# A change to a kernel

A Trainium2 kernel in Tile for eight cores. Each change is traced through the code before it is run; then its result is given, and at the end why.

## The inputs

From the reference program:

~~~python
D_MODEL = 1024
BATCH = 1
SEQ = 4096
DEPTH = 1
N_META = 16
LRU_WIDTH = 1024
LRU_HEADS = 8
LRU_BLOCK = LRU_WIDTH // LRU_HEADS
CONV_WIDTH = 4
LRU_C = 8.0
RET_HEADS = 8
RET_QK_DIM = 64
RET_V_DIM = 128
RET_QK_WIDTH = RET_HEADS * RET_QK_DIM
RET_WIDTH = RET_HEADS * RET_V_DIM
CHUNK = 128
ROPE_BASE = 10000.0
MIX_WIDTH = LRU_WIDTH + RET_WIDTH
SPLIT_SIZES = (LRU_WIDTH, LRU_WIDTH, RET_QK_WIDTH, RET_QK_WIDTH, RET_WIDTH, RET_WIDTH)
IN_WIDTH = sum(SPLIT_SIZES)
EPS = 1e-6
kernel_name = 'hymba_style_rglru_retention_hybrid'
_first_inputs = setup_float32
_narrow_inputs = setup_float32
~~~

The reference program's inputs, by name, type and shape, before any split over the cores:

~~~text
x: bfloat16 [1, 4096, 1024]
meta_tokens: bfloat16 [16, 1024]
norm_gain: bfloat16 [1, 1024]
w_in: bfloat16 [1, 1024, 5120]
conv_w: bfloat16 [1, 4, 1024]
conv_b: bfloat16 [1, 1024]
w_rg: bfloat16 [1, 8, 128, 128]
b_rg: bfloat16 [1, 1024]
w_ig: bfloat16 [1, 8, 128, 128]
b_ig: bfloat16 [1, 1024]
lru_lambda: bfloat16 [1, 1024]
ret_norm_gain: bfloat16 [1, 1024]
w_out: bfloat16 [1, 2048, 1024]
final_norm_gain: bfloat16 [1024]
~~~

## The kernel

This version passes the check below. Parts that the changes do not touch are left out, as marked.

~~~python
import numpy as np
import ml_dtypes
import concourse.bass as bass
import concourse.tile as tile
from concourse import mybir
from concourse.kernels.custom_comms.operand import get_peer_info
from concourse.libnrt import PhysicalAddress, logical_to_physical_core_id
F32 = mybir.dt.float32
BF = mybir.dt.bfloat16
ACT = mybir.ActivationFunctionType
ALU = mybir.AluOpType
GROUPS = [list(range(8))]
NT = 528
PRE = 16
EPS = 1e-6
SET_EXP = "exp_and_others"
SET_LN = "natural_log_exp_and_others"
SET_SQRT = "sqrt_and_others"
SET_SILU = "silu_and_others"
C_LX, C_LG, C_Q, C_K, C_V, C_RG = 0, 1024, 2048, 2560, 3072, 4096
def input_shard_spec():
    return {}
def _tables():
    h = np.arange(8, dtype=np.float64)
    logg = np.log1p(-np.exp2(-5.0 - h))
    p = np.arange(128)
# ... lines 27 to 41 stand in the diff
    for r in range(8):
        pos = (512 * r + np.arange(NT)).astype(np.float32)
        ang = (pos[:, None] * inv[None, :]).astype(np.float32).astype(np.float64)
        f = p % 32
        sgn = np.where((p % 64) < 32, -1.0, 1.0)
# ... lines 47 to 72 stand in the diff
    return PhysicalAddress.from_phys(
        logical_to_physical_core_id(base, arm.node_id_4), node_id=arm.node_id_4
    )
def kernel(tc: tile.TileContext, ins: dict, outs: list) -> None:
    nc = tc.nc
    PE, DVE, SC, PL, SP = nc.tensor, nc.vector, nc.scalar, nc.gpsimd, nc.sync
    out = outs[0]
    x, meta, w_in, w_out = ins["x"], ins["meta_tokens"], ins["w_in"], ins["w_out"]
    tb, tcs, tf = _tables()
    d_cb = nc.inline_tensor(tb, name="tab_b")
    d_cs = nc.inline_tensor(tcs, name="tab_cs")
    d_cf = nc.inline_tensor(tf, name="tab_f")
    from contextlib import ExitStack
    with ExitStack() as es:
        cst = es.enter_context(tc.sbuf_pool(name="cst", bufs=1))
        wp = es.enter_context(tc.sbuf_pool(name="wp", bufs=6))
        big = es.enter_context(tc.sbuf_pool(name="big", bufs=1))
        drp = es.enter_context(tc.tile_pool(name="drp", bufs=1, space=bass.MemoryType.DRAM))
        ps1 = es.enter_context(ExitStack())
        psA = ps1.enter_context(tc.psum_pool(name="psA", bufs=2))
# ... lines 93 to 125 stand in the diff
                    in_=x[0, bass.ds(pid * 512 + c * 128, n * 128), :].rearrange("(c p) d -> p c d", p=128),
                )
            load_x(0, 1)
            load_x(1, 1)
# ... lines 130 to 148 stand in the diff
            for e in range(2):
                for hf in range(2):
                    t = wp.tile([128, 8, 512], BF, name=f"wo{e}{hf}", tag="w")
                    SP.dma_start(
                        out=t[:],
                        in_=w_out[0, e * 1024 : (e + 1) * 1024, hf * 512 : (hf + 1) * 512].rearrange(
                            "(k p) c -> p k c", p=128
                        ),
# ... lines 157 to 164 stand in the diff
            ss = st.tile([128, 5], F32, name="ss")
            rs = st.tile([128, 5], F32, name="rs")
            def sumsq(c, eng):
                src, n = (xs[:, c], 128) if c < 4 else (xpre[:], 16)
                junk = st.tile([128, 1024], BF, name=f"junk{eng}")
                if eng == 0:
                    SC.activation(junk[:n], src, ACT.Square, accum_out=ss[:n, c : c + 1])
                else:
                    DVE.scalar_tensor_tensor(
                        junk[:n], src, 1.0, src, ALU.mult, ALU.mult, accum_out=ss[:n, c : c + 1]
                    )
            def rstd(c0, c1, n):
                SC.activation(rs[:n, c0:c1], ss[:n, c0:c1], ACT.Ln, scale=1.0 / 1024, bias=EPS)
                SC.activation(rs[:n, c0:c1], rs[:n, c0:c1], ACT.Exp, scale=-0.5)
            def norm_t(c):
                src, n = (xs[:, c], 128) if c < 4 else (xpre[:], 16)
                xn = st.tile([128, 1024], BF, name="xn", tag="xn", bufs=2)
                DVE.tensor_scalar(xn[:n], src, rs[:n, c : c + 1], None, ALU.mult)
# ... lines 183 to 188 stand in the diff
                    uT[:, 0:nk, c0 : c0 + n],
                    tp[:, 0:nk, 0:n],
                    gain[:, 0:nk].unsqueeze(2).to_broadcast([128, nk, n]),
                    ALU.mult,
                )
                for k in range(nk, 8):
                    SC.activation(uT[:, k, c0 : c0 + n], tp[:, k, 0:n], ACT.Copy, scale=gain[:, k : k + 1])
            with tc.manual_schedule(engines={mybir.EngineType.Activation}):
# ... lines 197 to 204 stand in the diff
                DVE.scalar_tensor_tensor(xpre[:], mt[:], flg[:16], xpre[:], ALU.mult, ALU.add)
                norm_t(0)
                norm_t(1)
                sumsq(3, 1)
                sumsq(4, 0)
                rstd(2, 4, 128)
                rstd(4, 5, 16)
# ... lines 212 to 218 stand in the diff
                al, e1, ln1, w1 = [sp1[:, n, :] for n in range(4)]
                DVE.tensor_scalar(al, lam, -1.0, None, ALU.mult)
                DVE.tensor_tensor(al, al, lam, ALU.max)
                SC.activation(e1, al, ACT.Exp, scale=-1.0)
                SC.activation(ln1, e1, ACT.Ln, bias=1.0)
                DVE.tensor_scalar(w1, e1, 1.0, -1.0, ALU.add, ALU.add)
                DVE.tensor_scalar(w1, w1, 1e-30, None, ALU.add)
                DVE.tensor_scalar(ln1, ln1, 1e-30, None, ALU.add)
                DVE.reciprocal(w1, w1)
                DVE.tensor_tensor(ln1, ln1, w1, ALU.mult)
                DVE.tensor_tensor(ln1, ln1, e1, ALU.mult)
                DVE.tensor_scalar(al, lam, -1.0, 0.0, ALU.mult, ALU.max)
                DVE.tensor_tensor(ln1, ln1, al, ALU.add)
# ... lines 232 to 263 stand in the diff
                return t.rearrange("p (a n) -> p a n", a=2)
            def proj2(w, j):
                ps = psA.tile([128, 2, 512], F32, name="ps2", tag="A")
                for k in range(8):
                    for a in range(2):
                        PE.matmul(
                            ps[:, a, 0:264],
                            w[:, k, j * 128 : (j + 1) * 128],
                            uT[:, k, a * 264 : (a + 1) * 264],
                            start=k == 0,
                            stop=k == 7,
                        )
                return ps[:, :, 0:264]
            def lru_front(j):
                ps = proj2(w_lx[j // 4], j % 4)
# ... lines 279 to 291 stand in the diff
                    ps = psA.tile([128, 2, 512], F32, name="ps2", tag="A")
                    for a in range(2):
                        PE.matmul(
                            ps[:, a, 0:264],
                            wg[:, g, j, :],
                            xc[j][:, a * 264 : (a + 1) * 264],
                            start=True,
                            stop=True,
                        )
                    gp.append(ps[:, :, 0:264])
                tr = lp.tile([128, NT], F32, name="tr", tag="tr", bufs=2)
                SC.activation(
                    half2(tr[:]), gp[0], ACT.Tanh, bias=hb[:, 0, j : j + 1], scale=0.5, accum_out=sums[:, j : j + 1]
                )
                SC.activation(half2(ti[j][:]), gp[1], ACT.Tanh, bias=hb[:, 1, j : j + 1], scale=0.5)
                SC.activation(a_t[j][:], tr[:], ACT.Exp, bias=nc4[:, j : j + 1], scale=nc4[:, j : j + 1])
                a2 = lp.tile([128, NT], F32, name="asq", tag="asq", bufs=2)
                PL.tensor_tensor(a2[:], a_t[j][:], a_t[j][:], ALU.mult)
                tl = lp.tile([128, NT], F32, name="tl", tag="tl", bufs=2)
                SC.activation(tl[:], tr[:], ACT.Tanh, bias=c4[:, j : j + 1], scale=c4[:, j : j + 1])
                DVE.tensor_reduce(spre[:, j : j + 1], tr[:, 0:PRE], mybir.AxisListType.X, ALU.add)
                DVE.scalar_tensor_tensor(b2[j][:], a2[:], 1.0, tl[:], ALU.add, ALU.mult)
                DVE.scalar_tensor_tensor(ti[j][:], ti[j][:], 1.0, xc[j][:], ALU.add, ALU.mult)
                PL.tensor_scalar(ti[j][:, 0:PRE], ti[j][:, 0:PRE], flg, None, ALU.mult)
            def rope(t, c0, n):
                for b in range(4):
                    s = b ^ 1
# ... lines 319 to 327 stand in the diff
            def v_proj(c):
                for a in range(2):
                    ps = psB.tile([128, 512], F32, name="psv1", tag="B")
                    for k in range(8):
                        PE.matmul(
                            ps[:],
                            uT[:, k, PRE + c * 128 : PRE + (c + 1) * 128],
                            w_v[a][:, k, :],
                            start=k == 0,
                            stop=k == 7,
                        )
                    SC.activation(vv[c][:, a * 512 : (a + 1) * 512], ps[:], ACT.Copy)
            def v_meta():
                psm = psB.tile([128, 8, 16], F32, name="psm", tag="B")
                for h in range(8):
                    for k in range(8):
                        PE.matmul(
                            psm[:, h, :],
                            w_v[h // 4][:, k, (h % 4) * 128 : (h % 4 + 1) * 128],
                            uT[:, k, 0:PRE],
# ... lines 348 to 350 left out
                vmT = lp.tile([128, 8, 16], BF, name="vmT")
                DVE.tensor_copy(vmT[:], psm[:])
                psv = psB.tile([16, 8, 128], BF, name="psv", tag="B")
                for h in range(8):
                    PE.transpose(psv[:, h, :], vmT[:, h, :], ident[:])
                SC.activation(vm[:], psv[:].rearrange("p h e -> p (h e)"), ACT.Copy)
            def k_tok(c):
                n = 128 if c < 4 else 16
                c0 = PRE + c * 128 if c < 4 else 0
                pk = psB.tile([128, 4, 128], BF, name="pk", tag="B")
# ... lines 361 to 537 stand in the diff
                        pS[:, hh, j, :],
                        kT[hh * 64 : hh * 64 + 64, j, PRE + c * 128 : PRE + (c + 1) * 128],
                        qT[hh * 64 : hh * 64 + 64, j, c * 128 : (c + 1) * 128],
                        start=True,
                        stop=True,
                    )
# ... lines 544 to 554 stand in the diff
                        pO[:, hh, j, :],
                        sm[:, hh, j, :],
                        vv[c][:, h * 128 : (h + 1) * 128],
                        start=j == 0,
                        stop=False,
                        skip_group_check=True,
                    )
                for h in range(8):
                    j, hh = h // 2, h % 2
# ... lines 564 to 570 stand in the diff
                    )
                bs = op.tile([128, 8, 6], F32, name="bs")
                mv = op.tile([128, 8, 2], F32, name="mv")
                rsd = op.tile([128, 2, 8], F32, name="rsd")
                for h in range(8):
# ... lines 576 to 582 stand in the diff
                for h in range(8):
                    if h % 4:
                        SC.activation(
                            on[:, h, :],
                            pO[:, h % 2, h // 2, :],
                            ACT.Identity,
                            scale=rsd[:, 0, h : h + 1],
                            bias=rsd[:, 1, h : h + 1],
                        )
                    else:
                        DVE.tensor_scalar(
                            on[:, h, :],
                            pO[:, h % 2, h // 2, :],
                            rsd[:, 0, h : h + 1],
                            rsd[:, 1, h : h + 1],
                            ALU.mult,
                            ALU.add,
# ... lines 600 to 626 stand in the diff
                        PE.matmul(
# ... lines 628 to 634 stand in the diff
                SC.activation(sq[:, 3:4], sq[:, 3:4], ACT.Exp, scale=-0.5)
                for a in range(2):
                    DVE.scalar_tensor_tensor(of[:, a], hr[:, a], sq[:, 3:4], fg2[:, a], ALU.mult, ALU.mult)
                send(c, of)
            def send(c, of):
                rows = out[0].rearrange("(r n p) f -> r n p f", r=8, n=4)[:, c]
                for arm in tc.SwitchCoreId([mybir.EngineType.Pool, mybir.EngineType.SP], n=256):
                    rank = arm.logical % 8
                    if rank:
                        peer = get_peer_info(arm.pa, _peer0(arm))
                        cc.remote_dma(
                            gath[c][rank],
                            of[:].rearrange("p a n -> p (a n)"),
                            remote_sem=cc.sems[c],
                            pid=peer.peer_pid,
                            routing_id=peer.peer_routing_id,
                            dma_engine_mask=_first8(peer.peer_dma_mask),
                        )
                    else:
                        cc.wait_entry_barrier(synchronizes=[gath[c][:]])
# ... lines 655 to 680 stand in the diff
~~~

## The check

Each version is built for the chip and then run in the instruction-level simulator with its race detector on. The run must end, and the outputs must be finite and agree with the reference within bounds. A version can fail by a data race, a semaphore race, a deadlock, NaN or inf, wrong values, a read of memory that it has not written, or a refusal by the build. The simulator fills memory that was never written with NaN and refuses most reads of bytes that still belong to an earlier tile. Tile gives a tile its slot at its first write; tiles of one tag take their slots in the order in which the code first writes them, while other ready work may be reordered; a deadlock over slots is found when the kernel is built.

## Change 1, to the kernel above

~~~diff
--- before.py
+++ after.py
@@ -27,15 +27,11 @@
     i = np.arange(128, dtype=np.float64)
     head_pj = 2 * np.arange(4)[None, :] + (p[:, None] >= 64)
     ident = np.eye(128)
-    mask = np.where(
-        i[None, None, :] >= i[:, None, None],
-        (np.exp(-(i[:, None] + 1.0) * logg[None, :]) / 8.0)[:, :, None],
-        0.0,
-    )
-    kappa = np.exp((i[None, None, :] + 1.0) * logg[head_pj][:, :, None])
-    cb = np.concatenate(
-        [ident, mask.reshape(128, -1), kappa.reshape(128, -1)], axis=1
-    ).astype(ml_dtypes.bfloat16)
+    n4 = np.arange(4, dtype=np.float64)
+    lg_ = logg[None, None, :]
+    kin = np.exp(-(i[:, None, None] + 1.0 + 128.0 * (n4[None, :, None] - 2.0)) * lg_) / 8.0
+    mask = np.where(i[None, None, None, :] >= i[:, None, None, None], kin[:, :, :, None], 0.0)
+    cb = np.concatenate([ident, mask.reshape(128, -1)], axis=1).astype(ml_dtypes.bfloat16)
     half = 32
     inv = (np.float32(10000.0) ** (-np.arange(half, dtype=np.float32) / half)).astype(np.float32)
     cs = np.zeros((8, 128, 2, NT), np.float32)
@@ -47,26 +43,27 @@
         cs[r, :, 0, :] = np.cos(ang).T[f]
         cs[r, :, 1, :] = np.sin(ang).T[f] * sgn[:, None]
     cs = cs.astype(ml_dtypes.bfloat16)
-    vdec = np.exp((127.0 - i)[:, None] * logg[None, :]) / 8.0
-    g128 = np.exp(128.0 * logg)[head_pj]
-    cf = np.zeros((8, 128, 71), np.float32)
+    kdec = np.exp((255.0 - i[:, None, None] - 128.0 * n4[None, :, None]) * lg_) / 8.0
+    scl = np.exp((i[:, None, None] + 1.0 + 128.0 * (n4[None, :, None] - 2.0)) * lg_)
+    epsk = EPS / scl**2
+    cf = np.zeros((8, 128, 123), np.float32)
     for r in range(8):
         w = np.zeros((128, 4, 7))
         for j in range(7):
             if j < r:
-                w[:, :, j] = np.exp(512.0 * (r - 1 - j) * logg)[head_pj]
-        cf[r, :, 0:8] = vdec
-        cf[r, :, 8:12] = g128
-        cf[r, :, 12:40] = w.reshape(128, 28)
+                w[:, :, j] = np.exp(512.0 * (r - j) * logg)[head_pj]
+        cf[r, :, 0:32] = kdec.reshape(128, 32)
+        cf[r, :, 32:60] = w.reshape(128, 28)
         m = (np.arange(7) < r).astype(np.float32)
-        cf[r, :, 40:47] = m * (np.arange(7) > 0)
-        cf[r, :, 47:54] = (1 - m) * (np.arange(7) > 0)
-        cf[r, :, 54:61] = m
+        cf[r, :, 60:67] = m * (np.arange(7) > 0)
+        cf[r, :, 67:74] = (1 - m) * (np.arange(7) > 0)
+        cf[r, :, 74:81] = m
         f = 1.0 if r == 0 else 0.0
-        cf[r, :, 61] = f
-        cf[r, :, 62] = 1 - f
-        dec = np.exp((15.0 - np.arange(16))[:, None] * logg[None, :]) / 8.0 * f
-        cf[r, :16, 63:71] = dec
+        cf[r, :, 81] = f
+        cf[r, :, 82] = 1 - f
+        dec = np.exp((271.0 - np.arange(16))[:, None] * logg[None, :]) / 8.0 * f
+        cf[r, :16, 83:91] = dec
+        cf[r, :, 91:123] = epsk.reshape(128, 32)
     return cb, cs, cf
 def _peer0(arm):
     base = arm.logical - arm.logical % 8
@@ -93,33 +90,38 @@
         psB = ps1.enter_context(tc.psum_pool(name="psB", bufs=4))
         pid = SP.partition_id()
         SC.preload_act_table_set(SET_LN)
-        cb = cst.tile([128, 1024 + 512], BF, name="cb")
+        cb = cst.tile([128, 4096], BF, name="cb")
         ident = cst.tile([128, 128], BF, name="ident")
-        maskb = cb[:, 0:1024].rearrange("p (h c) -> p h c", h=8)
-        kap = cb[:, 1024:1536].rearrange("p (j c) -> p j c", j=4)
+        maskb = cb[:].rearrange("p (n j a c) -> p n a j c", n=4, j=4, a=2)
         cs = cst.tile([128, 2, NT], BF, name="cs")
-        cf = cst.tile([128, 71], F32, name="cf")
-        vdec, g128 = cf[:, 0:8], cf[:, 8:12]
-        wR = cf[:, 12:40].rearrange("p (j r) -> p j r", j=4)
-        mA, nA, mH = cf[:, 40:47], cf[:, 47:54], cf[:, 54:61]
-        flg, nflg = cf[:, 61:62], cf[:, 62:63]
-        mdec = cf[:16, 63:71]
+        cf = cst.tile([128, 123], F32, name="cf")
+        kdec = cf[:, 0:32].rearrange("p (n h) -> p n h", n=4)
+        wU = cf[:, 32:60]
+        mA, nA, mH = cf[:, 60:67], cf[:, 67:74], cf[:, 74:81]
+        flg, nflg = cf[:, 81:82], cf[:, 82:83]
+        mdec = cf[:16, 83:91]
+        epsk = cf[:, 91:123].rearrange("p (n h) -> p n h", n=4)
+        xs = big.tile([128, 4, 1024], BF, name="xs")
+        fg = cst.tile([128, 1024], BF, name="fg")
+        wd = big.tile([128, 28, 128], BF, name="wd")
         with tc.sbuf_pool(name="st", bufs=1) as st:
             warm = st.tile([128, 512], BF, name="warm")
             DVE.memset(warm[:], 0.0)
             wps = psB.tile([128, 512], F32, name="wps", tag="B")
-            for n in range(12):
+            for n in range(16):
                 PE.matmul(wps[:], warm[:, 0:128], warm[:], start=True, stop=True)
-            vrow = st.tile([80, 128], BF, name="vrow")
-            xs = st.tile([128, 4, 1024], BF, name="xs")
+            vrowA = st.tile([56, 128], BF, name="vrowA")
+            vrowB = st.tile([24, 128], BF, name="vrowB")
             xp = st.tile([16, 1024], BF, name="xp")
             mt = st.tile([16, 1024], BF, name="mt")
             SC.dma_start(out=ident[:], in_=d_cb[:, 0:128])
-            SC.dma_start(out=mt[:], in_=meta[:, :])
-            for n, nm in enumerate(["norm_gain", "conv_b", "b_rg", "b_ig", "lru_lambda", "ret_norm_gain"]):
-                PL.dma_start(out=vrow[n * 8 : n * 8 + 8, :], in_=ins[nm][0, :].rearrange("(t c) -> t c", c=128))
-            PL.dma_start(out=vrow[48:80, :], in_=ins["conv_w"][0].rearrange("k (t c) -> (k t) c", c=128))
-            PL.dma_start(out=cb[:], in_=d_cb[:, 128:1664])
+            for n, nm in enumerate(["norm_gain", "conv_b", "lru_lambda"]):
+                SC.dma_start(out=vrowA[n * 8 : n * 8 + 8, :], in_=ins[nm][0, :].rearrange("(t c) -> t c", c=128))
+            SC.dma_start(out=vrowA[24:56, :], in_=ins["conv_w"][0].rearrange("k (t c) -> (k t) c", c=128))
+            PL.dma_start(out=mt[:], in_=meta[:, :])
+            for n, nm in enumerate(["b_rg", "b_ig", "ret_norm_gain"]):
+                PL.dma_start(out=vrowB[n * 8 : n * 8 + 8, :], in_=ins[nm][0, :].rearrange("(t c) -> t c", c=128))
+            PL.dma_start(out=fg[:], in_=ins["final_norm_gain"][:].unsqueeze(0).to_broadcast([128, 1024]))
             def load_x(c, n):
                 SP.dma_start(
                     out=xs[:, c : c + n, :],
@@ -130,19 +132,25 @@
             SP.dma_start(out=cf[:], in_=d_cf[bass.ds(pid, 1), :, :].rearrange("o p f -> p (o f)"))
             SP.dma_start(out=xp[:], in_=x[0, bass.ds(((pid + 7) % 8) * 512 + 496, 16), :])
             load_x(2, 2)
-            def load_w(col, name):
+            def load_w(col, name, parts=1):
                 t = wp.tile([128, 8, 512], BF, name=name, tag="w")
-                SP.dma_start(out=t[:], in_=w_in[0, :, col : col + 512].rearrange("(k p) c -> p k c", p=128))
+                n = 512 // parts
+                for b in range(parts):
+                    SP.dma_start(
+                        out=t[:, :, b * n : (b + 1) * n],
+                        in_=w_in[0, :, col + b * n : col + (b + 1) * n].rearrange("(k p) c -> p k c", p=128),
+                    )
                 return t
-            w_lx = [load_w(C_LX, "wlx0")]
+            w_lx = [load_w(C_LX, "wlx0", 2)]
+            w_k = load_w(C_K, "wk")
             wg = big.tile([128, 2, 8, 128], BF, name="wg")
             SP.dma_start(out=wg[:, 0], in_=ins["w_rg"][0].rearrange("h i j -> i h j"))
             SP.dma_start(out=wg[:, 1], in_=ins["w_ig"][0].rearrange("h i j -> i h j"))
-            w_k = load_w(C_K, "wk")
             w_lx.append(load_w(C_LX + 512, "wlx1"))
             SP.dma_start(out=cs[:], in_=d_cs[bass.ds(pid, 1)].rearrange("o p a t -> p (o a) t"))
             w_v = [load_w(C_V + 512 * i, f"wv{i}") for i in range(2)]
             w_q = load_w(C_Q, "wq")
+            SP.dma_start(out=cb[:], in_=d_cb[:, 128:4224])
             w_lg = [load_w(C_LG + 512 * i, f"wlg{i}") for i in range(2)]
             w_rg = [load_w(C_RG + 512 * i, f"wrg{i}") for i in range(2)]
             w_o = []
@@ -157,8 +165,9 @@
                     )
                     w_o.append(t)
             vec = cst.tile([128, 10, 8], F32, name="vec")
-            gain, convb, brg, big_, lam, rgain = [vec[:, n, :] for n in range(6)]
-            cw = [vec[:, 6 + n, :] for n in range(4)]
+            gain, convb, lam = [vec[:, n, :] for n in range(3)]
+            cw = [vec[:, 3 + n, :] for n in range(4)]
+            rgain = vec[:, 9, :]
             hb = cst.tile([128, 2, 8], F32, name="hb")
             uT = big.tile([128, 8, NT], BF, name="uT")
             xpre = st.tile([16, 1024], BF, name="xpre")
@@ -183,6 +192,9 @@
                 tp = psB.tile([128, 8, 128], BF, name="tp", tag="B")
                 for k in range(8):
                     PE.transpose(tp[:, k, 0:n], xn[:n, k * 128 : (k + 1) * 128], ident[:n, :n])
+                if c < 3:
+                    for _ in range(3):
+                        PE.matmul(wps[:], warm[:, 0:128], warm[:], start=True, stop=True)
                 c0 = PRE + c * 128 if c < 4 else 0
                 nk = 5 if c < 4 else 8
                 DVE.tensor_tensor(
@@ -197,8 +209,8 @@
                 sumsq(0, 0)
                 sumsq(1, 1)
                 vps = psB.tile([128, 80], BF, name="vps", tag="B")
-                PE.transpose(vps[:], vrow[:], ident[:80, :80])
-                DVE.tensor_copy(vec[:].rearrange("p a t -> p (a t)"), vps[:])
+                PE.transpose(vps[:, 0:56], vrowA[:], ident[:56, :56])
+                DVE.tensor_copy(vec[:, 0:7, :].rearrange("p a t -> p (a t)"), vps[:, 0:56])
                 rstd(0, 2, 128)
                 sumsq(2, 0)
                 DVE.tensor_scalar(xpre[:], xp[:], nflg[:16], None, ALU.mult)
@@ -212,7 +224,12 @@
                 norm_t(4)
                 norm_t(2)
                 norm_t(3)
-                DVE.tensor_scalar(hb[:], vec[:, 2:4, :], 0.5, None, ALU.mult)
+                vps2 = psB.tile([128, 24], BF, name="vps2", tag="B")
+                PE.transpose(vps2[:], vrowB[:], ident[:24, :24])
+                DVE.tensor_copy(vec[:, 7:10, :].rearrange("p a t -> p (a t)"), vps2[:])
+                DVE.tensor_scalar(hb[:], vec[:, 7:9, :], 0.5, None, ALU.mult)
+                for i in range(28):
+                    PL.tensor_scalar(wd[:, i, :], ident[:], wU[:, i : i + 1], None, ALU.mult)
                 c4 = cst.tile([128, 8], F32, name="c4")
                 nc4 = cst.tile([128, 8], F32, name="nc4")
                 sp1 = st.tile([128, 4, 8], F32, name="sp1")
@@ -232,32 +249,29 @@
                 DVE.tensor_scalar(c4[:], ln1, 4.0, None, ALU.mult)
                 DVE.tensor_scalar(nc4[:], ln1, -4.0, None, ALU.mult)
                 SC.preload_act_table_set(SET_EXP)
-        hy = big.tile([128, 8, 512], BF, name="hy")
-        lg = big.tile([128, 8, 512], BF, name="lg")
-        rg = big.tile([128, 8, 512], BF, name="rg")
         kT = big.tile([128, 4, NT], BF, name="kT")
         qT = big.tile([128, 4, 512], BF, name="qT")
         vv = [big.tile([128, 1024], BF, name=f"v{c}") for c in range(4)]
         vm = big.tile([16, 1024], BF, name="vm")
         kt = [big.tile([128, 512], BF, name=f"kt{c}") for c in range(4)]
         ktm = big.tile([16, 512], BF, name="ktm")
-        KV = [big.tile([128, 4, 128], BF, name=f"kv{c}") for c in range(4)]
-        KVm = big.tile([128, 4, 128], F32, name="kvm")
+        Tc = [big.tile([128, 4, 128], BF, name=f"Tc{c}") for c in range(4)]
         Sall = big.tile([128, 8, 512], BF, name="Sall")
         Sloc = big.tile([128, 512], BF, name="Sloc")
-        Rf = [big.tile([128, 4, 128], F32, name=f"Rf{i}") for i in range(2)]
-        Rb = [big.tile([128, 4, 128], BF, name=f"Rb{c}") for c in range(4)]
+        Ub = [big.tile([128, 4, 128], BF, name=f"Ub{c}") for c in range(4)]
         Lall = big.tile([128, 8, 16], F32, name="Lall")
         Lloc = big.tile([128, 8, 2], F32, name="Lloc")
         hin = big.tile([128, 8], F32, name="hin")
         h15 = big.tile([128, 8], F32, name="h15")
+        lq = es.enter_context(tc.sbuf_pool(name="lq", bufs=1))
+        a_t = [lq.tile([128, NT], F32, name=f"at{j}") for j in range(8)]
+        ti = [lq.tile([128, NT], BF, name=f"ti{j}") for j in range(8)]
+        xc = [lq.tile([128, NT], BF, name=f"xc{j}") for j in range(8)]
+        b2 = [lq.tile([128, NT], BF, name=f"b2{j}") for j in range(8)]
+        hy = [t[:, 0:512] for t in xc]
+        lg = [t[:, 0:512] for t in b2]
         with tc.sbuf_pool(name="lru", bufs=1) as lp:
-            a_t = [lp.tile([128, NT], F32, name=f"at{j}") for j in range(8)]
-            xc = [lp.tile([128, NT], BF, name=f"xc{j}") for j in range(8)]
-            ti = [lp.tile([128, NT], BF, name=f"ti{j}") for j in range(8)]
-            b2 = [lp.tile([128, NT], BF, name=f"b2{j}") for j in range(8)]
             swp = lp.tile([128, 4, NT], BF, name="swp")
-            tmp = lp.tile([128, 4, NT], BF, name="tmp")
             sums = lp.tile([128, 8], F32, name="sums")
             spre = lp.tile([128, 8], F32, name="spre")
             def half2(t):
@@ -279,13 +293,16 @@
                 lx = lp.tile([128, 3 + NT], BF, name="lx", tag="lx", bufs=2)
                 DVE.memset(lx[:, 0:3], 0.0)
                 SC.activation(half2(lx[:, 3 : 3 + NT]), ps, ACT.Copy)
-                cv = lp.tile([128, NT], F32, name="cv", tag="cv", bufs=2)
+                cv = [lp.tile([128, NT], BF, name=f"cv{n}", bufs=2 if n == 3 else 1) for n in range(4)]
+                PL.tensor_scalar(cv[0][:], lx[:, 0:NT], cw[0][:, j : j + 1], None, ALU.mult)
                 DVE.tensor_scalar(
-                    cv[:], lx[:, 3 : 3 + NT], cw[3][:, j : j + 1], convb[:, j : j + 1], ALU.mult, ALU.add
-                )
-                for n, s in ((2, 2), (1, 1)):
-                    DVE.scalar_tensor_tensor(cv[:], lx[:, s : s + NT], cw[n][:, j : j + 1], cv[:], ALU.mult, ALU.add)
-                DVE.scalar_tensor_tensor(xc[j][:], lx[:, 0:NT], cw[0][:, j : j + 1], cv[:], ALU.mult, ALU.add)
+                    cv[3][:], lx[:, 3 : 3 + NT], cw[3][:, j : j + 1], convb[:, j : j + 1], ALU.mult, ALU.add
+                )
+                for n in (2, 1):
+                    DVE.tensor_scalar(cv[n][:], lx[:, n : n + NT], cw[n][:, j : j + 1], None, ALU.mult)
+                DVE.tensor_tensor(cv[3][:], cv[3][:], cv[2][:], ALU.add)
+                DVE.tensor_tensor(cv[1][:], cv[1][:], cv[0][:], ALU.add)
+                DVE.tensor_tensor(xc[j][:], cv[3][:], cv[1][:], ALU.add)
             def lru_gates(j):
                 gp = []
                 for g in range(2):
@@ -319,9 +336,9 @@
                     PL.dma_start(out=swp[b * 32 : b * 32 + 32, :, 0:n], in_=t[s * 32 : s * 32 + 32])
                 co = cs[:, 0:1, c0 : c0 + n].to_broadcast([128, 4, n])
                 si = cs[:, 1:2, c0 : c0 + n].to_broadcast([128, 4, n])
-                DVE.tensor_tensor(tmp[:, :, 0:n], t, co, ALU.mult)
+                DVE.tensor_tensor(t, t, co, ALU.mult)
                 DVE.tensor_tensor(swp[:, :, 0:n], swp[:, :, 0:n], si, ALU.mult)
-                DVE.tensor_tensor(t, tmp[:, :, 0:n], swp[:, :, 0:n], ALU.add)
+                DVE.tensor_tensor(t, t, swp[:, :, 0:n], ALU.add)
             def k_proj(j):
                 ps = proj2(w_k, j)
                 SC.activation(half2(kT[:, j, :]), ps, ACT.Copy)
@@ -361,177 +378,154 @@
                 for j in range(4):
                     PE.transpose(pk[:n, j, :], kT[:, j, c0 : c0 + n], ident[:])
                 dst = kt[c] if c < 4 else ktm
-                dec = vdec if c < 4 else mdec
+                dec = kdec[:, c, :] if c < 4 else mdec
                 DVE.tensor_tensor(
                     dst[:].rearrange("p (h d) -> p h d", h=8),
                     pk[:n].rearrange("p j (a d) -> p (j a) d", a=2),
                     dec.unsqueeze(2).to_broadcast([n, 8, 64]),
                     ALU.mult,
                 )
-            def kv_mm(kt_, v_):
+            def kv_all():
                 ps = psB.tile([128, 4, 128], F32, name="pkv", tag="B")
-                for j in range(4):
-                    for hh in range(2):
-                        h = 2 * j + hh
-                        PE.matmul(
-                            ps[hh * 64 : hh * 64 + 64, j, :],
-                            kt_[:, h * 64 : h * 64 + 64],
-                            v_[:, h * 128 : (h + 1) * 128],
-                            start=True,
-                            stop=True,
-                        )
-                return ps
+                for c in range(5):
+                    kt_, v_ = (ktm, vm) if c == 0 else (kt[c - 1], vv[c - 1])
+                    for j in range(4):
+                        for hh in range(2):
+                            h = 2 * j + hh
+                            PE.matmul(
+                                ps[hh * 64 : hh * 64 + 64, j, :],
+                                kt_[:, h * 64 : h * 64 + 64],
+                                v_[:, h * 128 : (h + 1) * 128],
+                                start=c == 0 and j == 0,
+                                stop=c == 4,
+                                skip_group_check=True,
+                            )
+                    if c < 4:
+                        SC.activation(Tc[c][:], ps[:], ACT.Copy)
+                    else:
+                        SC.activation(Sloc[:], ps[:].rearrange("p j e -> p (j e)"), ACT.Copy)
             def q_proj(j):
                 ps = psB.tile([128, 512], F32, name="psq", tag="B")
                 for k in range(8):
                     PE.matmul(ps[:], w_q[:, k, j * 128 : (j + 1) * 128], uT[:, k, PRE:NT], start=k == 0, stop=k == 7)
-                DVE.tensor_tensor(
-                    qT[:, j, :].rearrange("p (n c) -> p n c", n=4),
-                    ps[:].rearrange("p (n c) -> p n c", n=4),
-                    kap[:, j : j + 1, :].to_broadcast([128, 4, 128]),
-                    ALU.mult,
-                )
+                SC.activation(qT[:, j, :], ps[:], ACT.Copy)
+            def u_state():
+                ps = psB.tile([128, 4, 128], F32, name="pU", tag="B")
+                for j in range(4):
+                    for r in range(7):
+                        PE.matmul(
+                            ps[:, j, :],
+                            wd[:, j * 7 + r, :],
+                            Sall[:, r, j * 128 : (j + 1) * 128],
+                            start=j == 0 and r == 0,
+                            stop=r == 6,
+                            skip_group_check=True,
+                        )
+                for c in range(4):
+                    DVE.tensor_tensor(Ub[c][:], ps[:], Tc[c][:], ALU.add)
+            order = tc.manual_schedule(engines={mybir.EngineType.Activation})
+            order.__enter__()
             lru_front(0)
+            lru_front(1)
             k_proj(0)
             k_proj(1)
-            lru_front(1)
+            lru_front(2)
             k_proj(2)
             k_proj(3)
             rope(kT[:], 0, NT)
-            lru_front(2)
             lru_gates(0)
+            lru_front(3)
             v_proj(0)
-            lru_front(3)
             lru_gates(1)
+            lru_front(4)
             v_proj(1)
-            lru_front(4)
             lru_gates(2)
+            lru_front(5)
             v_proj(2)
-            lru_front(5)
             lru_gates(3)
+            lru_front(6)
             v_proj(3)
-            lru_front(6)
             lru_gates(4)
+            lru_front(7)
             v_meta()
             for c in range(5):
                 k_tok(c)
-            lru_front(7)
             lru_gates(5)
-            ps = kv_mm(ktm, vm)
-            SC.activation(KVm[:], ps[:], ACT.Copy)
-            cur = KVm
-            for c in range(4):
-                ps = kv_mm(kt[c], vv[c])
-                SC.activation(KV[c][:], ps[:], ACT.Copy)
-                nxt = Rf[c % 2] if c < 3 else None
-                for j in range(4):
-                    o = nxt[:, j, :] if nxt is not None else Sloc[:, j * 128 : (j + 1) * 128]
-                    DVE.scalar_tensor_tensor(o, cur[:, j, :], g128[:, j : j + 1], ps[:, j, :], ALU.mult, ALU.add)
-                cur = nxt
+            q_proj(0)
+            lru_gates(6)
+            kv_all()
             with tc.collective(replica_groups=GROUPS, shared_outs=[Sall[:]], sems=1) as cc:
                 inc = cc.remote_dma_broadcast_einops(Sall[:], Sloc[:], remote_sem=cc.sems[0], repeat="R p f -> S p R f")
                 cc.wait_inc(cc.sems[0], inc, acquire=[Sall[:]])
-            q_proj(0)
-            lru_gates(6)
             q_proj(1)
             lru_gates(7)
             q_proj(2)
             q_proj(3)
             rope(qT[:], PRE, 512)
+            DVE.tensor_tensor(sums[:], sums[:], spre[:], ALU.subtract)
+            DVE.scalar_tensor_tensor(sums[:], sums[:], 512.0, nc4[:], ALU.add, ALU.mult)
+            SC.activation(Lloc[:, :, 0], sums[:], ACT.Exp)
             SC.preload_act_table_set(SET_SQRT)
             for j in range(8):
                 SC.activation(b2[j][:], b2[j][:], ACT.Sqrt, scale=0.25)
                 DVE.tensor_tensor(ti[j][:], b2[j][:], ti[j][:], ALU.mult)
                 hs = lp.tile([128, NT], F32, name="hs", tag="tl", bufs=2)
                 DVE.tensor_tensor_scan(hs[:], a_t[j][:], ti[j][:], 0.0, ALU.mult, ALU.add)
-                DVE.tensor_copy(Lloc[:, j, 1:2], hs[:, NT - 1 : NT])
-                DVE.tensor_copy(h15[:, j : j + 1], hs[:, PRE - 1 : PRE])
-            DVE.tensor_tensor(sums[:], sums[:], spre[:], ALU.subtract)
-            DVE.scalar_tensor_tensor(sums[:], sums[:], 512.0, nc4[:], ALU.add, ALU.mult)
-            SC.preload_act_table_set(SET_EXP)
-            SC.activation(Lloc[:, :, 0], sums[:], ACT.Exp)
+                PL.tensor_copy(Lloc[:, j, 1:2], hs[:, NT - 1 : NT])
+                PL.tensor_copy(h15[:, j : j + 1], hs[:, PRE - 1 : PRE])
             with tc.collective(replica_groups=GROUPS, shared_outs=[Lall[:]], sems=1) as cc:
                 inc = cc.remote_dma_broadcast_einops(
                     Lall[:], Lloc[:].rearrange("p t a -> p (t a)"), remote_sem=cc.sems[0], repeat="R p f -> S p R f"
                 )
                 cc.wait_inc(cc.sems[0], inc, acquire=[Lall[:]])
-            SC.preload_act_table_set(SET_SILU)
-            for t, w2 in ((lg, w_lg), (rg, w_rg)):
-                for j in range(8):
-                    ps = psB.tile([128, 512], F32, name="psg", tag="B")
-                    for k in range(8):
-                        PE.matmul(
-                            ps[:],
-                            w2[j // 4][:, k, (j % 4) * 128 : (j % 4 + 1) * 128],
-                            uT[:, k, PRE:NT],
-                            start=k == 0,
-                            stop=k == 7,
-                        )
-                    SC.activation(t[:, j, :], ps[:], ACT.Silu)
-                    if t is rg:
-                        PL.tensor_scalar(t[:, j, :], t[:, j, :], rgain[:, j : j + 1], None, ALU.mult)
-            SC.preload_act_table_set(SET_LN)
-            for j in range(4):
-                for r in range(7):
-                    DVE.scalar_tensor_tensor(
-                        Rf[0][:, j, :],
-                        Sall[:, r, j * 128 : (j + 1) * 128],
-                        wR[:, j, r : r + 1],
-                        (KVm if r == 0 else Rf[0])[:, j, :],
-                        ALU.mult,
-                        ALU.add,
-                    )
-            d0 = lp.tile([128, 8, 7], F32, name="d0")
-            d1 = lp.tile([128, 8, 7], F32, name="d1")
-            Lv = Lall[:, 0:7, :].rearrange("p r (t a) -> p t r a", a=2)
-            def bc(v):
-                return v.unsqueeze(1).to_broadcast([128, 8, 7])
-            DVE.tensor_tensor(d0[:], Lv[:, :, :, 0], bc(mA), ALU.mult)
-            DVE.tensor_tensor(d0[:], d0[:], bc(nA), ALU.add)
-            DVE.tensor_tensor(d1[:], Lv[:, :, :, 1], bc(mH), ALU.mult)
-            d2 = lp.tile([128, 8, 7], F32, name="d2")
-            DVE.tensor_tensor_scan(
-                d2[:].rearrange("p t r -> p (t r)"),
-                d0[:].rearrange("p t r -> p (t r)"),
-                d1[:].rearrange("p t r -> p (t r)"),
-                0.0,
-                ALU.mult,
-                ALU.add,
-            )
-            DVE.tensor_tensor(hin[:], d2[:, :, 6], h15[:], ALU.add)
-            for j in range(8):
-                DVE.tensor_tensor_scan(
-                    hy[:, j, :], a_t[j][:, PRE:NT], ti[j][:, PRE:NT], hin[:, j : j + 1], ALU.mult, ALU.add
-                )
-                DVE.tensor_tensor(hy[:, j, :], hy[:, j, :], lg[:, j, :], ALU.mult)
-        for c in range(4):
-            SC.activation(Rb[c][:], Rf[c % 2][:], ACT.Copy)
-            if c < 3:
-                for j in range(4):
-                    DVE.scalar_tensor_tensor(
-                        Rf[(c + 1) % 2][:, j, :],
-                        Rf[c % 2][:, j, :],
-                        g128[:, j : j + 1],
-                        KV[c][:, j, :],
-                        ALU.mult,
-                        ALU.add,
-                    )
-        ps1.close()
+        SC.preload_act_table_set(SET_SILU)
+        def gate(t, w2, j):
+            ps = psB.tile([128, 512], F32, name="psg", tag="B")
+            for k in range(8):
+                PE.matmul(
+                    ps[:],
+                    w2[j // 4][:, k, (j % 4) * 128 : (j % 4 + 1) * 128],
+                    uT[:, k, PRE:NT],
+                    start=k == 0,
+                    stop=k == 7,
+                )
+            SC.activation(t[j], ps[:], ACT.Silu)
+            if t is not lg:
+                PL.tensor_scalar(t[j], t[j], rgain[:, j : j + 1], None, ALU.mult)
         gath = [drp.tile([8, 128, 1024], BF, name=f"gath{c}") for c in range(4)]
         with (
             tc.sbuf_pool(name="op", bufs=2) as op,
-            tc.psum_pool(name="psS", bufs=2) as psS,
-            tc.psum_pool(name="psP", bufs=3) as psP,
-            tc.psum_pool(name="psT", bufs=1) as psT,
             tc.collective(replica_groups=GROUPS, shared_outs=[g[:] for g in gath], sems=4) as cc,
         ):
-            fg = op.tile([128, 1024], BF, name="fg", bufs=1)
-            SC.dma_start(out=fg[:], in_=ins["final_norm_gain"][:].unsqueeze(0).to_broadcast([128, 1024]))
-            xr = op.tile([128, 4, 1024], BF, name="xr", bufs=1)
-            SP.dma_start(out=xr[:], in_=x[0, bass.ds(pid * 512, 512), :].rearrange("(c p) d -> p c d", p=128))
             on_, yr, pss = {}, {}, {}
+            rgt = op.tile([128, 8, 512], BF, name="rgt", bufs=1)
+            rg = [rgt[:, j, :] for j in range(8)]
+            def lru_tail():
+                d0 = op.tile([128, 8, 7], F32, name="d0")
+                d1 = op.tile([128, 8, 7], F32, name="d1")
+                Lv = Lall[:, 0:7, :].rearrange("p r (t a) -> p t r a", a=2)
+                def bc(v):
+                    return v.unsqueeze(1).to_broadcast([128, 8, 7])
+                DVE.tensor_tensor(d0[:], Lv[:, :, :, 0], bc(mA), ALU.mult)
+                DVE.tensor_tensor(d0[:], d0[:], bc(nA), ALU.add)
+                DVE.tensor_tensor(d1[:], Lv[:, :, :, 1], bc(mH), ALU.mult)
+                d2 = op.tile([128, 8, 7], F32, name="d2")
+                DVE.tensor_tensor_scan(
+                    d2[:].rearrange("p t r -> p (t r)"),
+                    d0[:].rearrange("p t r -> p (t r)"),
+                    d1[:].rearrange("p t r -> p (t r)"),
+                    0.0,
+                    ALU.mult,
+                    ALU.add,
+                )
+                DVE.tensor_tensor(hin[:], d2[:, :, 6], h15[:], ALU.add)
+                for j in range(8):
+                    DVE.tensor_tensor_scan(
+                        hy[j], a_t[j][:, PRE:NT], ti[j][:, PRE:NT], hin[:, j : j + 1], ALU.mult, ALU.add
+                    )
+                    (DVE if j % 2 else PL).tensor_tensor(hy[j], hy[j], lg[j], ALU.mult)
             def att_s(c):
-                pS = psS.tile([128, 2, 4, 128], F32, name="pS", tag="A")
+                pS = psA.tile([128, 2, 4, 128], F32, name="pS", tag="A")
                 for h in range(8):
                     j, hh = h // 2, h % 2
                     PE.matmul(
@@ -544,11 +538,11 @@
                 sm = op.tile([128, 2, 4, 128], BF, name="sm")
                 for hh in range(2):
                     DVE.tensor_tensor(
-                        sm[:, hh], pS[:, hh], maskb.rearrange("p (j a) c -> p a j c", a=2)[:, hh], ALU.mult
+                        sm[:, hh], pS[:, hh], maskb[:, c, hh], ALU.mult
                     )
                 return sm
             def att_o(c, sm):
-                pO = psS.tile([128, 2, 4, 128], F32, name="pO", tag="A")
+                pO = psA.tile([128, 2, 4, 128], F32, name="pO", tag="A")
                 for h in range(8):
                     j, hh = h // 2, h % 2
                     PE.matmul(
@@ -564,7 +558,7 @@
                     PE.matmul(
                         pO[:, hh, j, :],
                         qT[hh * 64 : hh * 64 + 64, j, c * 128 : (c + 1) * 128],
-                        Rb[c][hh * 64 : hh * 64 + 64, j, :],
+                        Ub[c][hh * 64 : hh * 64 + 64, j, :],
                         start=False,
                         stop=True,
                         skip_group_check=True,
@@ -576,7 +570,8 @@
                     DVE.bn_stats(bs[:, h, :], pO[:, h % 2, h // 2, :])
                 for h in range(8):
                     DVE.bn_aggr(mv[:, h, :], bs[:, h, :])
-                SC.activation(rsd[:, 0, :], mv[:, :, 1], ACT.Ln, bias=EPS)
+                DVE.tensor_tensor(rsd[:, 0, :], mv[:, :, 1], epsk[:, c, :], ALU.add)
+                SC.activation(rsd[:, 0, :], rsd[:, 0, :], ACT.Ln)
                 SC.activation(rsd[:, 0, :], rsd[:, 0, :], ACT.Exp, scale=-0.5)
                 DVE.scalar_tensor_tensor(rsd[:, 1, :], mv[:, :, 0], -1.0, rsd[:, 0, :], ALU.mult, ALU.mult)
                 on = op.tile([128, 8, 128], BF, name="on")
@@ -600,27 +595,27 @@
                         )
                 on_[c] = on
             def att_t(c):
-                pT = psT.tile([128, 8, 128], BF, name="pT")
+                pT = psB.tile([128, 8, 128], BF, name="pT", tag="B")
                 for h in range(8):
                     PE.transpose(pT[:, h, :], on_[c][:, h, :], ident[:])
                 y = op.tile([128, 8, 128], BF, name="yr")
-                DVE.tensor_tensor(y[:], pT[:], rg[:, :, c * 128 : (c + 1) * 128], ALU.mult)
+                DVE.tensor_tensor(y[:], pT[:], rgt[:, :, c * 128 : (c + 1) * 128], ALU.mult)
                 yr[c] = y
             def out_l(c):
                 pss[c] = []
                 for a in range(2):
-                    ps = psP.tile([128, 512], F32, name="psO")
+                    ps = psB.tile([128, 512], F32, name="psO", tag="B")
                     for e in range(8):
                         PE.matmul(
-                            ps[:], hy[:, e, c * 128 : (c + 1) * 128], w_o[a][:, e, :], start=e == 0, stop=False,
+                            ps[:], hy[e][:, c * 128 : (c + 1) * 128], w_o[a][:, e, :], start=e == 0, stop=False,
                             skip_group_check=True,
                         )
                     pss[c].append(ps)
             def out_r(c):
                 hr = op.tile([128, 2, 512], F32, name="hr")
-                oo = op.tile([128, 512], BF, name="oo")
+                oo = op.tile([128, 512], BF, name="oo", bufs=1)
                 sq = op.tile([128, 4], F32, name="sq")
-                of = op.tile([128, 2, 512], BF, name="of", bufs=4)
+                of = op.tile([128, 2, 512], BF, name="of", bufs=3)
                 fg2 = fg[:].rearrange("p (a n) -> p a n", a=2)
                 for a in range(2):
                     for e in range(8):
@@ -628,7 +623,7 @@
                             pss[c][a][:], yr[c][:, e, :], w_o[2 + a][:, e, :], start=False, stop=e == 7,
                             skip_group_check=True,
                         )
-                    DVE.tensor_tensor(hr[:, a], pss[c][a][:], xr[:, c, a * 512 : (a + 1) * 512], ALU.add)
+                    DVE.tensor_tensor(hr[:, a], pss[c][a][:], xs[:, c, a * 512 : (a + 1) * 512], ALU.add)
                     SC.activation(oo[:], hr[:, a], ACT.Square, accum_out=sq[:, a : a + 1])
                 DVE.tensor_tensor(sq[:, 2:3], sq[:, 0:1], sq[:, 1:2], ALU.add)
                 SC.activation(sq[:, 3:4], sq[:, 2:3], ACT.Ln, scale=1.0 / 1024, bias=EPS)
@@ -655,26 +650,39 @@
                         cc.wait_inc(cc.sems[c], 7 * 8, acquire=[gath[c][:]])
                         SP.dma_start(out=rows[0], in_=of[:].rearrange("p a n -> p (a n)"))
                         SP.dma_start(out=rows[1:8], in_=gath[c][1:8])
-            sm0 = att_s(0)
-            att_o(0, sm0)
-            sm1 = att_s(1)
+            sm = {}
+            for j in range(8):
+                gate(lg, w_lg, j)
+            u_state()
+            lru_tail()
+            for j in range(4):
+                gate(rg, w_rg, j)
+            sm[0] = att_s(0)
+            gate(rg, w_rg, 4)
+            gate(rg, w_rg, 5)
+            gate(rg, w_rg, 6)
+            gate(rg, w_rg, 7)
+            SC.preload_act_table_set(SET_LN)
+            att_o(0, sm[0])
+            sm[1] = att_s(1)
             out_l(0)
+            att_o(1, sm[1])
             att_t(0)
-            att_o(1, sm1)
             out_r(0)
-            sm2 = att_s(2)
+            sm[2] = att_s(2)
             out_l(1)
+            att_o(2, sm[2])
             att_t(1)
-            att_o(2, sm2)
             out_r(1)
-            sm3 = att_s(3)
+            sm[3] = att_s(3)
             out_l(2)
+            att_o(3, sm[3])
             att_t(2)
-            att_o(3, sm3)
             out_r(2)
             out_l(3)
             att_t(3)
             out_r(3)
+            order.__exit__(None, None, None)
 def _first8(mask):
     bits = [b for b in range(16) if mask >> b & 1][-8:]
     return sum(1 << b for b in bits)
~~~

### Trace

1. The diff, in order.
- Tables: `mask` gains a chunk axis, `kappa` goes, and `kdec`, `scl`, `epsk` arrive. `cb` is 128+4096 columns and `cf` is 123.
- Head: `cb`, `cf` views, `xs` moved to `big`, `fg` to `cst`, new `wd`. `vrow` is split into A (56 rows) and B (24 rows). Loads move between queues and `load_w` gains parts.
- `norm_t` adds three dummy matmuls into `wps` (tag "B"). `vps2` is added and `wd` is built on Pool.
- `lq` replaces part of `lp`. `hy` and `lg` alias `xc` and `b2`. The conv uses four bf16 `cv` tiles, and `rope` works in place.
- `kv_all` accumulates five groups in one bank, with `Tc`, `Sloc`, `u_state` and `Ub`.
- Manual Activation order covers the rest of the kernel. Exp for `Lloc` comes before Sqrt, and small copies move to Pool.
- psS/psP/psT go; psA/psB stay. `of` bufs=3, `oo` bufs=1, `xs` replaces `xr`, new issue order.

2. Retention algebra. Let t=128n+i. `kdec` is g^(255-t)/8. The meta row m has t=m-16, so 255-t=271-m, which is `dec`. `kin` is g^(255-s)/8. `scl` has exponent i+1+128(n-2)=t-255. The product scl·kin gives g^(t-s)/8 for a pair. Prior core j is at distance 512(r-j), and `w` is `np.exp(512.0 * (r - j) * logg)`. All three agree. `scl` is never applied: normalising with var+EPS/scl² equals normalising scl·o with EPS, and the mean scales alike. `epsk[:, c, :]` is [128,8] with tokens on partitions, as in `pO`. For head 0 (logg≈-0.0317) the extremes are about e^8.1, so `epsk` lies between 1e-13 and about 12, inside fp32. Closed.

3. Indices. `maskb` from "p (n j a c)" puts head 2j+a at [n,a,j], and `maskb[:, c, hh]` is [128,4,128] like `sm[:, hh]`. The `cf` ranges 0:32, 32:60, 60:67, 67:74, 74:81, 81, 82, 83:91, 91:123 are disjoint and the views match. `d_cb[:, 128:4224]` is 4096 wide.
`vrowA` holds gain, convb, lam, then 32 conv rows, so `vec` 0..6 with cw at 3+n. `vrowB` gives 7, 8, 9: `vec[:, 7:9, :]` is the two gate biases and 9 is `rgain`. Each is written before its first read. Closed.

4. Does `kv_all` keep its sums? `ps` is 4·128·4=2048 bytes, one bank. At c=0, j=0, hh=0 start clears the bank on partitions 0–63; hh=1 clears 64–127. For j=1..3 start is False on clear bits, so they overwrite. The Trainium skill's PSUM page says a matmul without first_mm overwrites where the bit is clear and adds where set, with clearing per bank and quadrant. At c=1 every bit is set, so everything adds. ACT copies before the next trip: Tc[0]=meta, Tc[1]=meta+chunk 0, Tc[3] adds chunk 2, Sloc after chunk 3. The PSUM page allows a synchronised read of a partial sum, and Tile orders the next matmul behind that read. Closed.

5. `u_state`: index j*7+r matches `w.reshape(128, 28)`. `wd` is a diagonal, so row p of Sall[r] is scaled by w[p]. start is only at j=0, r=0; the other j find clear bits. For r at or above the core's rank the weight is 0 against broadcast, finite data. `Ub[c]` takes one PSUM and one SBUF input on DVE, which is legal.

6. Slots of "B" in the opening. `wps` is held through `norm_t(2)`, while `vps`, tp0, tp1, tp4, tp2 come before its last matmul. Could tp4 need `wps`'s slot? Under strict rotation it would. Slots come from a free pool, however: `vps` is freed by the `DVE.tensor_copy(vec[:, 0:7, :]...` line and tp0 by its gain multiply, neither needing tp4. Three circulating slots suffice.

7. PSUM total: psA 2×2 banks plus psB 4×1 is 8. In the tail, `out_l(0)` holds two B tiles, `att_t(0)` a third, and `out_r(0)` frees the pair before `out_l(1)`. A tiles alternate pS, pO, each read before a third is written. `on` has two live at `att_o(1)`, and `att_t(0)` frees one before `att_o(2)`. No cycle.

8. Weight slots: 14 tiles over 6. lg0..wo01 take the slots of the first six (wlx0, wk, wlx1, wv0, wv1, wq). The last two wo need lg0 and lg1, released by `gate(lg, w_lg, j)`, which needs `uT`, `b2` and a B slot, and no collective. The mask load precedes `w_lg` on SP. Closed.

9. Space at the tail, bytes per partition, tiles rounded to 32.
cst: 8192+256+2112+512+2048+320+64+32+32=13568.
wp: 6·8192=49152.
big: 8192+7168+4096+8448+4224+4096+8192+2048+4096+1024+4096+8192+1024+4096+512+64+32+32=69632.
lq: 16896+3·8448=42240.
op: rgt 8192, d0–d2 1344, sm 4096, bs/mv/rsd 640, on 4096, yr 4096, hr 8192, oo 1024, sq 64, of 6144=37888.
Sum 212480 against about 212,800: about 300 spare. A second `oo` buffer would exceed it, so the margin is thin but positive. During `lp`: swp 4224, lx 2176, cv 5280, tr/asq/tl 12672, vmT 256, small 64=24672, lower than op.

10. Aliases. `lg[j]` overwrites `b2[j]` after the `DVE.tensor_tensor(ti[j][:], b2[j][:], ti[j][:]` read. `hy[j]` overwrites `xc[j]`, last read by the gate matmuls and the ti product. Tile orders both. `xs` has no later writer, so the residual holds x. In `rope`, the swap DMAs read `t` before the in-place multiply, a tracked WAR.

11. Tables and engines. Exp for `Lloc` runs under SET_EXP, before SET_SQRT. All eight rg gates precede SET_LN, so Ln, Exp and Square follow it. The Pool additions touch SBUF only: `wd`, `cv[0]`, `Lloc`/`h15` copies, the hy product. `cv[0]` reads `lx` after its memset and Copy. The bf16 conv taps add rounding near 2^-9 per term, small beside the bf16 `xc`.

12. `of` with three slots: of(3) reuses of(0). Its readers are the rank's `cc.remote_dma` or rank 0's `rows[0]` store after `wait_inc` on `cc.sems[0]`. Chunk 0 sends on other cores do not need rank 0's chunk 3, so there is no cross-core cycle. How the source of `cc.remote_dma` is released is not printed; as an accessor, its release would order DVE's write.

13. Weighing. No certain fault appears. The riskiest new access is the reuse of `of`, closed as far as printed by Tile's release on all accessors; next are the about 300 spare bytes. The accumulating `kv_all` closes on `start=c == 0 and j == 0`. The forecast is a pass.

Verdict before the run: it passes the check (chance of passing: 75 in 100).

### Result

The version passed the check.

## Why change 1 passed

A near version read memory that it had not written, or went out of bounds:

~~~text
concourse.bass_interp.WorkerFailure: Worker process crashed during simulation: 1 (exit code 1), 2 (exit code 1), 3 (exit code 1), 4 (exit code 1), 5 (exit code 1), 6 (exit code 1), 7 (exit code 1), 8 (exit code 1)
Worker 1 raised RuntimeError: Attempt to read data for sbuf tensor uT_198 (id: 35) accessed memory that's partially uninitialized
(The other workers' errors are in this exception's `raised`, and on stderr.)
~~~

From that version to this one:

~~~diff
--- before.py
+++ after.py
@@ -194,5 +194,5 @@
                     PE.transpose(tp[:, k, 0:n], xn[:n, k * 128 : (k + 1) * 128], ident[:n, :n])
                 if c < 3:
-                    for n in range(3):
+                    for _ in range(3):
                         PE.matmul(wps[:], warm[:, 0:128], warm[:], start=True, stop=True)
                 c0 = PRE + c * 128 if c < 4 else 0
~~~

The easiest place to break was the trio of dummy matmuls put in the middle of `norm_t`. The function sets `src, n = (xs[:, c], 128) if c < 4 else (xpre[:], 16)` and uses `n` again after the new loop, in `uT[:, 0:nk, c0 : c0 + n]`, `tp[:, 0:nk, 0:n]`, the broadcast shape and the ACT copies.

The near version wrote `for n in range(3)`, which leaves `n` at 2 for chunks 0, 1 and 2. Each of those then wrote 2 of its 128 columns of `uT`: 16–17, 144–145 and 272–273. `norm_t(3)` and `norm_t(4)` skip the loop and were whole. All shapes still matched, so the build had nothing to refuse, and a later reader met unwritten bytes. The message names `uT_198` as "partially uninitialized"; the reader is likely a `proj2` matmul over `uT[:, k, a * 264 : (a + 1) * 264]`.

`for _ in range(3):` keeps `n` at 128. The rule is Python's: a `for` target rebinds a local of the function, and a loop adds no scope. The other changes hold on the algebra, the bank flags and the slot releases.

The trace in hindsight. The forecast was right, but the trace did not examine the place where the near version failed. Step 6 met the dummy matmuls only as a question of "B" slots, and nowhere asked what `n` holds after the loop. The pass rests mainly on steps 2, 4 and 9. Recounted, the space sum is 13568+49152+69632+42240+37888=212480, about 300 below the limit of about 212,800, and the exponents and bank flags agree with the code.

Two steps are false in a detail, and their conclusions stand. Step 6 has tp0 freed by its gain multiply alone, but for `c < 4` the ACT copies of `k` 5 to 7 read it too; they do not need tp4 either. Step 12 has rank 0's `rows[0]` store come after the wait, but by default `cc.wait_inc` only announces the count and holds no engine. Later accesses of `gath[c]`, such as the `rows[1:8]` store, wait for the count, but the `rows[0]` store reads `of`.

Step 6 rested on slots from a free pool, and step 12 on the unprinted release of the source of `cc.remote_dma`. The run settles that this version builds, finds no slot cycle and reports no race on `of`; it settles nothing about the chip.

To carry over. When a loop is inserted into the middle of a helper function, check that its loop variable is not a local that later lines of that function still use as a slice bound.
